# Hybrid SSM and sparse-attention block with MLP, prompt and sample tokens

A Trainium2 kernel in Tile, and a series of changes to it. Each change is traced through the code, then its result is given.

The kernel normalises prompt, meta and sample tokens, projects them through `w_in` with operands split into high and low float32r parts, and parks intermediates in DRAM tiles such as `d_x`, `d_bc`, `d_z` and `d_y`. The SSM part runs four groups: generators in the `Pipe` objects `conv` and `scan` advance one segment per `push`, oldest unit first, so that convolution tiles, sample states and chunks interleave in the code. Attention over selected keys, the output projections and the MLP follow, with TensorE products accumulating in eight PSUM banks shared by the tags `w`, `a` and `s`. Pools give each tag a fixed number of slots, and the dependencies recorded in code order supply all semaphores between engines and DMAs.

## The inputs

The reference program's inputs, by name, type and shape:

~~~text
x_prompt: float32 [1, 512, 1024]
x_sample: float32 [8, 8, 1024]
cache_k: float32 [1, 80, 128, 4, 64]
cache_v: float32 [1, 80, 128, 4, 64]
cache_kidx: float32 [1, 80, 128, 64]
state_ssm: float32 [1, 8, 32, 64, 128]
state_conv: float32 [1, 8, 3, 3072]
page_table: int32 [8, 8]
meta_tokens: float32 [16, 1024]
norm1_w: float32 [1, 1024]
w_in: float32 [1, 1024, 9320]
conv_w: float32 [1, 4, 3072]
conv_b: float32 [1, 3072]
dt_bias: float32 [1, 32]
a_log: float32 [1, 32]
d_skip: float32 [1, 32]
ssm_norm_w: float32 [1, 2048]
w_ssm_proj: float32 [1, 2048, 1024]
w_attn_proj: float32 [1, 1024, 1024]
w_out: float32 [1, 1024, 1024]
norm2_w: float32 [1, 1024]
w_up: float32 [1, 1024, 4096]
w_down: float32 [1, 4096, 1024]
final_norm_w: float32 [1024]
~~~

## The kernel

This version passes the check below. Parts that the changes do not touch are left out, as marked.

~~~python
from contextlib import ExitStack
import numpy as np
import concourse.bass as bass
import concourse.tile as tile
from concourse import mybir
from concourse._compat import with_exitstack
FT = mybir.dt.float32
FR = mybir.dt.float32r
BF = mybir.dt.bfloat16
I32 = mybir.dt.int32
AF = mybir.ActivationFunctionType
OP = mybir.AluOpType
AX = mybir.AxisListType.X
D, KD = 1024, 8
NP, NS, NM = 512, 64, 16
NT, NQ = 592, 576
HT, HQ = 296, 288
C_Z, C_X, C_DT, C_Q, C_K, C_QI, C_KI, C_GS, C_GA = 0, 2048, 5120, 5152, 6176, 6688, 7200, 7272, 8296
EPS = 1e-6
BIG = 1.0e30
NEG = -3.0e38
MARK = -3.3e38
TOP_P, TOP_S = 128, 256
LT = [144, 272, 400, 528]
LO = [0, 144, 416, 816]
CONSTS = {}
# ... lines 27 to 56 left out
CST = _consts()
@with_exitstack
def body(ctx, tc, a, o):
    nc = tc.nc
    SB, PS, DR = bass.MemoryType.SB, bass.MemoryType.PSUM, bass.MemoryType.DRAM
    act, dve, pool, pe, sy = nc.scalar, nc.vector, nc.gpsimd, nc.tensor, nc.sync
    WB = (2, 3)
    cp = ctx.enter_context(tc.tile_pool(name="cp", bufs=1))
    wp = ctx.enter_context(tc.tile_pool(name="wp", bufs=WB[1]))
    psp = ctx.enter_context(tc.tile_pool(name="psp", bufs=1, space=PS))
    drp = ctx.enter_context(tc.tile_pool(name="drp", bufs=1, space=DR))
    PSB = {"w": 2, "a": 3, "s": 3}
    def pst(tag):
        return psp.tile([128, 512], FT, tag=tag, name=tag, bufs=PSB[tag])
    class Pipe:
        def __init__(self):
            self.live = []
        def push(self, unit=None):
            if unit is not None:
                self.live.append(unit)
            self.live = [u for u in self.live if next(u, self) is not self]
        def run(self, units=()):
            for u in units:
                self.push(u)
            while self.live:
                self.push()
    alt = [0]
    def mis():
        alt[0] += 1
        return pst("as"[alt[0] % 2])
    def flat(t):
        return t.rearrange("p a b -> p (a b)")
    KEPT = CONSTS["in32"][1]
    cst = [cp.tile([128, KEPT], FT, name="cst")]
    def K(n):
        s, e = CONSTS[n]
        return cst[0][:, s:e] if e <= KEPT else cst[1][:, s - KEPT:e - KEPT]
    idf, tri = K("ident"), K("tri")
    def split(raw, hi, lo, lo_eng=None):
        act.activation(hi, raw, AF.Copy)
        (lo_eng or pool).tensor_tensor(lo, raw, hi.bitcast(FT), op=OP.subtract)
    def weights(parts, at=None):
        raw = wp.tile([128, 8, 128], FT, tag="wr", name="wr", bufs=WB[0])
        lo, hi = [(at[0] if at else wp).tile([128, 8, 128], FR, tag=n, name=n, bufs=at[2] if at else WB[1])
                  for n in (at[1] if at else ("wl", "wh"))]
        for sel, src in parts:
            sy.dma_start(sel(raw), src)
        split(raw, hi, lo)
        return hi, lo
    def block(src, r0, c0, kt=8):
        return src[r0:r0 + 128 * kt, c0:c0 + 128].rearrange("(k p) c -> p k c", p=128)
    def whole(src, r0, c0):
        return weights([(lambda r: r, block(src, r0, c0))])
    def mm3(ps, w, xh, xl, c0, c1):
        hi, lo = w
        for k in range(8):
            for i, (p, q) in enumerate(((hi, xh), (hi, xl), (lo, xh))):
                x = q[k] if isinstance(q, list) else q[:, k, :]
                pe.matmul(ps[:, :c1 - c0], p[:, k, :], x[:, c0:c1], start=(k == 0 and i == 0), stop=(k == 7 and i == 2))
    w_in = a["w_in"][0]
    def rows(src, n):
        return bass.AP(tensor=src.tensor, offset=src.offset, ap=[[0, 128], [1, n]])
    def rstd_of(dst, ssq, n, cols, p=128):
        dve.tensor_scalar(dst, ssq, 1.0 / n, EPS, op0=OP.mult, op1=OP.add)
        pool.tensor_tensor(dst, dst, K("half")[:p, :cols], op=OP.pow)
    u_stack = ctx.enter_context(ExitStack())
    up = u_stack.enter_context(tc.tile_pool(name="up", bufs=1, side="right"))
    pf = u_stack.enter_context(tc.tile_pool(name="pf", bufs=1, side="right"))
    a_stack = ctx.enter_context(ExitStack())
    ap_ = a_stack.enter_context(tc.tile_pool(name="ap", bufs=1))
    KT = ap_.tile([128, 2, NT], FT, name="KT")
    Vt = ap_.tile([128, 6, 256], FT, name="Vt")
    am = ap_.tile([128, 1344], FT, name="am")
    scs = pf.tile([128, 1032], FT, name="scs")
    uh = up.tile([128, KD, NT], FR, name="uh")
    ul = up.tile([128, KD, NT], FR, name="ul")
    scT = pf.tile([128, 24, 24], FT, name="scT")
    cwT = pf.tile([128, 120], FT, name="cwT")
    nwT = pf.tile([128, 16], FT, name="nwT")
    xp, xs, meta = a["x_prompt"][0], a["x_sample"].rearrange("b s d -> (b s) d"), a["meta_tokens"]
    p0_stack = ctx.enter_context(ExitStack())
    p0 = p0_stack.enter_context(tc.tile_pool(name="p0", bufs=1))
    def load_x(t, dst):
        if t < 4:
            sy.dma_start(dst, xp[128 * t:128 * t + 128])
        else:
            sy.dma_start(dst[0:64], xs)
    wrow = p0.tile([128, D], FT, name="w1row")
    xts = []
    for t in range(5):
        xt = p0.tile([128, D], FT, tag="xt", name="xt", bufs=5)
# ... lines 148 to 157 left out
    ssq = p0.tile([128, 5], FT, name="ssq1")
    rs = p0.tile([128, 5], FT, name="rs1")
    for t in range(5):
        n = 128 if t < 4 else 80
        xt = xts[t]
        jk = p0.tile([128, D], FT, tag="jk", name="jk", bufs=2)
        act.activation(jk[:n], xt[:n], AF.Square, accum_out=ssq[:n, t:t + 1])
        rstd_of(rs[:n, t:t + 1], ssq[:n, t:t + 1], D, 1, n)
        xn = p0.tile([128, D], FT, tag="jk", name="xn", bufs=2)
# ... lines 167 to 176 left out
    cwr = p0.tile([128, 128], FT, name="cwr")
# ... lines 178 to 182 left out
    nwr = p0.tile([16, 128], FT, name="nwr")
# ... lines 184 to 187 left out
    scr = p0.tile([24, 3072], FT, name="scr")
# ... lines 189 to 195 left out
    def pieces(n):
        return [(c, min(c + 512, n)) for c in range(0, n, 512)]
    d_g = drp.tile([2, 8, 128, NQ], FT, name="d_g")
    d_ma = drp.tile([8, 128, NQ], FT, name="d_ma")
    d_q = drp.tile([8, 128, NQ], FT, name="d_q")
    d_x = drp.tile([NT, 2048], FT, name="d_x")
    d_b = drp.tile([NT, 512], FT, name="d_b")
    d_bc = drp.tile([8, 128, NT], FT, name="d_bc")
    d_z = drp.tile([16, 128, NQ], FT, name="d_z")
    d_y = drp.tile([16, 128, NQ], FT, name="d_y")
    d_ac = drp.tile([32, 640], FT, name="d_ac")
    d_ec = drp.tile([32, 640], FT, name="d_ec")
    d_xd = drp.tile([16, 128, NT], FT, name="d_xd")
    d_wi = drp.tile([8, 8, 8], FT, name="d_wi")
    d_ms = drp.tile([128, 1088], FT, name="d_ms")
    def inproj(parts, n=HT, w=None):
        w = w or weights(parts)
        out = []
        for h in range(2):
            ps = pst("w")
            mm3(ps, w, uh, ul, h * n, h * n + n)
            out.append(ps)
        return out
    def in_cols(c0):
        return [(lambda r: r, block(w_in, 0, c0))]
    def timed(dst, ps, n=128):
        act.activation(dst[:, 16:312], ps[0][:n, 0:296], AF.Copy)
        act.activation(dst[:, 312:528], ps[1][:n, 0:216], AF.Copy)
        act.activation(dst[:, 0:16], ps[1][:n, 280:296], AF.Copy)
        act.activation(dst[:, 528:592], ps[1][:n, 216:280], AF.Copy)
    def plain(dst, ps, n=HT, func=AF.Copy, scale=1.0):
        for h in range(2):
            act.activation(dst[:, h * n:(h + 1) * n], ps[h][:, :n], func, scale=scale)
    idx = cp.tile([128, 8], I32, name="idx")
    idx2 = cp.tile([128, 8, 2], I32, name="idx2")
    dts = pf.tile([128, 5, 32], FT, name="dts")
    acum = pf.tile([128, 5, 32], FT, name="acum")
    wdt = pf.tile([128, 5, 32], FT, name="wdt")
    elast = pf.tile([128, 4, 32], FT, name="elast")
    elc = pf.tile([128, 16, 8], FT, name="elc")
    dsc = pf.tile([128, 16], FT, name="dsc")
# ... lines 237 to 239 left out
    wds = pf.tile([96, 2, 32], FT, name="wds")
    with tc.tile_pool(name="p1", bufs=1) as p1:
        cst.append(p1.tile([128, CST.shape[1] - KEPT], FT, name="cst1"))
        sy.dma_start(cst[1], a["cst"][:, KEPT:])
        sm_tok = p1.tile([128, 5, 128], FT, name="sm_tok")
        smT = p1.tile([128, NT], FT, name="smT")
        plain(smT, inproj(None, w=w0))
        kiT = p1.tile([128, NT], FT, name="kiT")
# ... lines 248 to 264 left out
        qS = p1.tile([128, 8, NP], FR, name="qS")
        qis = p1.tile([128, 4, NS], FT, name="qis")
# ... lines 267 to 275 left out
        kS = p1.tile([128, 528], FR, name="kS")
        kL = p1.tile([128, 528], FR, name="kL")
        split(kiT[:, 0:528], kS, kL)
        pt = p1.tile([128, 64], I32, name="pt")
        ptf = p1.tile([128, 8, 8], FT, name="ptf")
        ptx = p1.tile([128, 8], FT, name="ptx")
# ... lines 282 to 289 left out
        wis = p1.tile([128, 4, 8], FT, name="wis")
        dve.tensor_scalar(wis, sm_tok[:, 0:4, 64:72], 8 ** -0.5, None, op0=OP.mult)
        for t in range(4):
            L = LT[t]
            sc = am[:, LO[t]:LO[t] + L]
            for h in range(8):
                lq = qS[:, h, 128 * t:128 * t + 128]
                r = p1.tile([128, 528], FT, tag="ri", name="ri", bufs=2)
# ... lines 298 to 307 left out
        QIz = p1.tile([128, 4, 128], FT, name="QIz")
# ... lines 309 to 314 left out
        wr4 = p1.tile([128, 4], FT, name="wr4")
# ... lines 316 to 319 left out
        def idx_unit(pr):
            kiP = p1.tile([128, 1032], FT, tag="kiP", name="kiP", bufs=2)
            kg = p1.tile([128, 8, 2, 64], FT, tag="kg", name="kg", bufs=2)
            for b2 in range(2):
                b = 2 * pr + b2
                kr = p1.tile([128, 512], FT, tag="kr", name="kr", bufs=2)
# ... lines 326 to 340 left out
            r = p1.tile([128, 1032], FT, tag="rs", name="rs_", bufs=4)
# ... lines 342 to 353 left out
        m8 = p1.tile([128, 4, 8], FT, name="m8")
# ... lines 355 to 361 left out
        brow = p1.tile([128, 2, 32], FT, name="brow")
        sy.dma_start(brow[:, 0, :], rows(a["dt_bias"], 32))
        sy.dma_start(brow[:, 1, :], rows(a["a_log"], 32))
        X = p1.tile([128, 5, 32], FT, name="X")
        dve.tensor_tensor(X, sm_tok[:, :, 96:128], brow[:, 0:1, :].to_broadcast([128, 5, 32]), op=OP.add)
        e_ = p1.tile([128, 5, 32], FT, name="e_")
        act.activation(e_, X, AF.Abs)
        act.activation(e_, e_, AF.Exp, scale=-1.0)
        s_ = p1.tile([128, 5, 32], FT, name="s_")
        w_ = p1.tile([128, 5, 32], FT, name="w_")
        q_ = p1.tile([128, 5, 32], FT, name="q_")
# ... lines 373 to 380 left out
        dve.tensor_scalar(X, X, 0.0, None, op0=OP.max)
        dve.scalar_tensor_tensor(dts, q_, 2.0, X, op0=OP.mult, op1=OP.add)
        an = p1.tile([128, 32], FT, name="an")
        act.activation(an, brow[:, 1, :], AF.Exp)
        aa = p1.tile([128, 5, 32], FT, name="aa")
        dve.scalar_tensor_tensor(aa, dts, -1.0, an[:, None, :].to_broadcast([128, 5, 32]), op0=OP.mult, op1=OP.mult)
        ps = mis()
        pe.matmul(ps[:, 0:128], tri, aa[:, 0:4, :], start=True, stop=True)
        pe.matmul(ps[:, 128:160], K("tri4"), aa[:, 4, :], start=True, stop=True)
        pe.matmul(ps[:, 160:288], K("ones"), aa[:, 0:4, :], start=True, stop=True)
        pe.matmul(ps[:, 288:320], K("blk4"), aa[:, 4, :], start=True, stop=True)
        dve.tensor_copy(flat(acum), ps[:, 0:160])
        act.activation(flat(elast), ps[:, 160:288], AF.Exp)
        dve.tensor_tensor(flat(wdt), ps[:, 160:320], flat(acum), op=OP.subtract)
        act.activation(wdt, wdt, AF.Exp)
        dve.tensor_tensor(wdt, wdt, dts, op=OP.mult)
        acT = p1.tile([32, 640], FT, name="acT")
        ps = mis()
        for t in range(4):
            pe.matmul(ps[:32, 128 * t:128 * t + 128], aa[:, t, :], tri, start=True, stop=True)
        act.activation(acT[:, 0:512], ps[:32, :], AF.Copy)
        ps = mis()
        pe.matmul(ps[:32, 0:128], aa[:, 4, :], K("tri4"), start=True, stop=True)
        dve.tensor_copy(acT[:, 512:640], ps[:32, 0:128])
        sy.dma_start(d_ac, acT)
        act.activation(acT, acT, AF.Exp)
        sy.dma_start(d_ec, acT)
        ps = mis()
        pe.matmul(ps[:32, 0:8], aa[:64, 4, :], K("in8")[:64], start=True, stop=True)
        el = p1.tile([32, 8], FT, name="el")
        act.activation(el, ps[:32, 0:8], AF.Exp)
        elm = p1.tile([32, 16, 8], FT, name="elm")
# ... lines 413 to 421 left out
        for ct in range(4):
            if ct >= 2:
                kvT.append(pf.tile([128, 619], FT, tag="fc", name="vT", bufs=2)[:, :NT])
            timed(kvT[ct], inproj(in_cols(C_K + 128 * ct)))
        for kt in range(6):
# ... lines 427 to 430 left out
            ko = flat(pf.tile([128, 5, 128], FT, tag="zk", name="ko", bufs=2))[:, 0:256]
# ... lines 432 to 436 left out
        for kp in range(8):
# ... lines 438 to 444 left out
            qs = pf.tile([128, 619], FT, tag="fr", name="qs", bufs=3)[:, :NQ]
            plain(qs, ps, HQ)
            sy.dma_start(d_q[kp], qs)
    def top_s():
        m8 = pf.tile([128, 8], FT, name="m8s")
        for i in range(TOP_S // 8):
            dve.max(m8, scs)
            dve.match_replace(scs, m8, scs, MARK)
            if i % 2:
                yield
        nm = pf.tile([128, 8], FT, name="nm")
        nm2 = pf.tile([128, 8, 8], FT, name="nm2")
        dve.tensor_scalar(nm, scs[:, 1024:1032], MARK, None, op0=OP.not_equal)
        dve.tensor_tensor(nm2, nm[:, None, :].to_broadcast([128, 8, 8]),
                          K("off8")[:, :, None].to_broadcast([128, 8, 8]), op=OP.max)
        dve.tensor_scalar(flat(nm2), flat(nm2), -BIG, None, op0=OP.mult)
        dve.tensor_scalar(scs[:, 0:1024], scs[:, 0:1024], MARK, -BIG, op0=OP.not_equal, op1=OP.mult)
        sy.dma_start(d_ms[:, 0:1024], scs[:, 0:1024])
        sy.dma_start(d_ms[:, 1024:1088], flat(nm2))
    def gate(gt, m):
        ps = inproj(in_cols((C_GS, C_GA)[gt] + 128 * m), n=HQ)
        tg = pf.tile([128, 619], FT, tag="fr", name="tg", bufs=3)[:, :NQ]
        plain(tg, ps, HQ, AF.Tanh, 0.5)
        sy.dma_start(d_g[gt, m], tg)
    def z_tile(j):
        ps = inproj(in_cols(C_Z + 128 * j), n=HQ)
        yield
        zt = pf.tile([128, 619], FT, tag="fz", name="zt", bufs=2)[:, :NQ]
        zl = pf.tile([128, 619], FT, tag="fz", name="zl", bufs=2)[:, :NQ]
        plain(zt, ps, HQ, AF.Tanh, 0.5)
        plain(zl, ps, HQ, AF.Copy, 0.5)
        dve.scalar_tensor_tensor(zt, zt, 1.0, zl, op0=OP.add, op1=OP.mult)
        sy.dma_start(d_z[j], zt)
    def conv_tile(ct):
        ps = inproj(in_cols(C_X + 128 * ct))
        yield
        rb = pf.tile([128, 619], FT, tag="fr", name="rb", bufs=3)
# ... lines 482 to 488 left out
        r27 = pf.tile([128, 27], FT, tag="r27", name="r27", bufs=2)
# ... lines 490 to 493 left out
        ro = pf.tile([27, 128], FT, tag="ro", name="ro", bufs=2)
# ... lines 495 to 497 left out
        ca = pf.tile([128, 619], FT, tag="fc", name="ca", bufs=2)
# ... lines 499 to 503 left out
        th = pf.tile([128, 619], FT, tag="fh", name="th", bufs=2)
# ... lines 505 to 515 left out
        if ct < 20:
            tk = pf.tile([128, 5, 128], FT, tag="zk", name="tk", bufs=2)
# ... lines 518 to 528 left out
    with tc.tile_pool(name="p3", bufs=1, reuse_waits="tile") as p3, \
            tc.tile_pool(name="p3s", bufs=1, reuse_waits="tile") as p3s:
        def bc8(v, n=128):
            return v[:, :, None].to_broadcast([n, 8, 64])
        def h8(v):
            return v.rearrange("p (h c) -> p h c", h=8)
        class G:
            pass
        def start(g):
            G.BT = p3.tile([128, NT], FT, tag="BT", name="BT", bufs=2)
            G.CT = p3.tile([128, NT], FT, tag="CT", name="CT", bufs=2)
            sy.dma_start(G.BT, d_bc[g])
            sy.dma_start(G.CT, d_bc[4 + g])
            gc = slice(512 * g, 512 * g + 512)
            g8 = slice(8 * g, 8 * g + 8)
            G.xt4 = p3s.tile([128, 512], FT, tag="xt4", name="xt4", bufs=1)
            sy.dma_start(G.xt4[:80], d_x[512:592, gc])
            G.Bm = p3s.tile([80, 128], FT, tag="Bm", name="Bm", bufs=1)
            sy.dma_start(G.Bm[64:80], d_b[576:592, 128 * g:128 * g + 128])
            pool.tensor_tensor(h8(G.xt4[64:80]), h8(G.xt4[64:80]), bc8(wdt[64:80, 4, g8], 16), op=OP.mult)
            xb = p3s.tile([96, 2, 512], FT, tag="sT", name="xb", bufs=1)
            Bb = p3s.tile([96, 2, 128], FT, tag="Bb", name="Bb", bufs=1)
            for q in range(2):
                r0 = 512 + 32 * q
                for r in range(3):
                    sy.dma_start(xb[32 * r:32 * r + 32, q, :], d_x[r0:r0 + 32, gc])
                    sy.dma_start(Bb[32 * r:32 * r + 32, q, :], d_b[r0:r0 + 32, 128 * g:128 * g + 128])
            for q in range(2):
                pool.tensor_tensor(h8(xb[:, q, :]), h8(xb[:, q, :]), bc8(wds[:, q, g8], 96), op=OP.mult)
            G.xr = p3s.tile([96, 2, 512], FR, tag="xr", name="xr", bufs=1)
            Bs = p3s.tile([96, 2, 128], FR, tag="Bs", name="Bs", bufs=1)
            for dst, src, lo in ((G.xr, xb, 32), (Bs, Bb, 64)):
                act.copy(dst, src)
                dve.tensor_tensor(dst[lo:lo + 32], src[lo:lo + 32], dst[lo:lo + 32].bitcast(FT), op=OP.subtract)
            G.Bz = p3s.tile([96, 2, 4, 128], FR, tag="Bz", name="Bz", bufs=1)
            for q in range(2):
                pool.tensor_tensor(G.Bz[:, q], Bs[:, q, None, :].bitcast(FT).to_broadcast([96, 4, 128]),
                                   K("in32")[:96, :, None].to_broadcast([96, 4, 128]), op=OP.mult)
            G.yi4 = p3s.tile([128, 4, 64], FT, tag="yi4", name="yi4", bufs=1)
        def load_c(g, c):
            xt = p3.tile([128, 512], FT, tag="xt", name="xt", bufs=3)
            Bt = p3.tile([128, 128], FT, tag="Bt", name="Bt", bufs=3)
            sy.dma_start(xt, d_x[128 * c:128 * c + 128, 512 * g:512 * g + 512])
            sy.dma_start(Bt, d_b[128 * c:128 * c + 128, 128 * g:128 * g + 128])
            return xt, Bt
        def weigh(g, v, dst, xt, n):
            pool.tensor_tensor(h8(dst[:n]), h8(xt[:n]), bc8(v[0][:n, v[1], 8 * g:8 * g + 8], n), op=OP.mult)
        def states(g, i):
            st = p3s.tile([128, 8, 128], FT, tag="st", name="st", bufs=2)
            r0 = 512 * g + 128 * i
            sy.dma_start(st, a["state_ssm"][0].rearrange("b h p n -> (h p) b n")[r0:r0 + 128])
            sT = p3s.tile([128, 8, 128], FT, tag="sT", name="sT", bufs=1)
            for q in range(2):
                pt_ = pst("a")
                pv = pt_.rearrange("p (k n) -> p k n", k=4)
                for b in range(4):
                    pe.transpose(pv[:, b, :], st[:, 4 * q + b, :], idf)
                act.copy(sT[:, 4 * q:4 * q + 4, :], pv)
            pool.tensor_tensor(st, st, elc[:, 4 * g + i, :, None].to_broadcast([128, 8, 128]), op=OP.mult)
            xr, Bz, CT, yi4 = G.xr, G.Bz, G.CT, G.yi4
            yield
            pj = pst("a")
            for b in range(8):
                q, r = divmod(b, 4)
                pe.matmul(pj[32 * r:32 * r + 32, 128 * q:128 * q + 128], CT[:, 8 * b:8 * b + 32], sT[:, b, :],
                          start=True, stop=True)
            yo = p3s.tile([128, 2, 128], FT, tag="yo", name="yo", bufs=2)
            act.copy(yo, pj[:, 0:256].rearrange("p (q n) -> p q n", q=2))
            for q in range(2):
                pn = pst("s")
                pe.matmul(pn, xr[:, q, 128 * i:128 * i + 128], Bz[:, q], start=True, stop=True)
                sv = st[:, 4 * q:4 * q + 4, :].rearrange("p b n -> p (b n)")
                dve.tensor_tensor(sv, sv, pn, op=OP.add)
            sy.dma_start(o[10][0].rearrange("b h p n -> (h p) b n")[r0:r0 + 128], st)
            yield
            ps = pst("a")
            for q in range(2):
                pe.transpose(ps[:, 128 * q:128 * q + 128], yo[:, q, :], idf)
            act.copy(yi4[:, i, :].rearrange("p (b s) -> p b s", s=8),
                     ps[:, 0:256].rearrange("p (b x) -> p b x", x=32)[:, :, 0:8])
        def chunk(g, c):
            g8 = slice(8 * g, 8 * g + 8)
            n = 128 if c < 4 else 64
            c0 = 80 + 128 * c if c < 4 else 0
            BT, CT, yi4 = G.BT, G.CT, G.yi4
            xt, Bt = load_c(g, c) if c < 4 else (G.xt4, None)
            g4 = slice(4 * g, 4 * g + 4)
            sz, xd, EB = [p3.tile([128, 4, 128], FT, tag=x, name=x, bufs=2) for x in ("sz", "xd", "EB")]
            sy.dma_start(sz[:, :, :n], d_z[g4, :, 128 * c:128 * c + n].rearrange("k p n -> p k n"))
            sy.dma_start(xd[:, :, :n], d_xd[g4, :, c0:c0 + n].rearrange("k p n -> p k n"))
            for e in range(2):
                src = d_ec[g8, 128 * c:128 * c + n].rearrange("(i e) n -> e i n", e=2)[e]
                sy.dma_start(EB[64 * e:64 * e + 64, :, :n], src[None].to_broadcast([64, 4, n]))
            bcs = []
            for q in range(2):
                bc = p3.tile([128, 4, 128], FT, tag="bc", name="bc", bufs=4)
                bcs.append(bc)
                h0 = 8 * g + 4 * q
                sy.dma_start(bc[:n, :, :n], d_ac[None, h0:h0 + 4, 128 * c:128 * c + n].to_broadcast([n, 4, n]))
                for i in range(4):
                    act.activation(bc[:n, i, :n], bc[:n, i, :n], AF.Relu, scale=-1.0,
                                   bias=acum[:n, c, h0 + i:h0 + i + 1])
                act.activation(bc[:n, :, :n], bc[:n, :, :n], AF.Exp, scale=-1.0)
            msk = tri if c < 4 else K("tri4")
            ps = pst("a")
            pe.matmul(ps[:n, :n], BT[:, c0:c0 + n], CT[:, c0:c0 + n], start=True, stop=True)
            cb = p3.tile([128, 128], FT, tag="cb", name="cb", bufs=2)
            dve.tensor_tensor(cb[:n, :n], ps[:n, :n], msk[:n, :n], op=OP.mult)
            yield
            py = pst("s")
            for hh in range(8):
                mt = bcs[hh // 4][:n, hh % 4, :n]
                dve.scalar_tensor_tensor(mt, mt, dts[:n, c, 8 * g + hh:8 * g + hh + 1], cb[:n, :n], op0=OP.mult, op1=OP.mult)
                pe.matmul(py[64 * (hh % 2):64 * (hh % 2) + 64, 128 * (hh // 2):128 * (hh // 2) + n],
                          xt[:n, 64 * hh:64 * hh + 64], mt, start=True, stop=True)
            if c == 4:
                hT = p3.tile([128, 512], FT, tag="hT", name="hT", bufs=2)
                ps = pst("s")
                pe.matmul(ps, G.Bm[64:80], xt[64:80], start=True, stop=True)
                act.copy(hT, ps)
                G.hT = hT
                pi = yi4
            else:
                pi = pst("s")
                for i in range(4):
                    pe.matmul(pi[:, 128 * i:128 * i + 128], G.hT[:, 128 * i:128 * i + 128], CT[:, c0:c0 + n], start=True, stop=True)
                pi = pi.rearrange("p (k n) -> p k n", k=4)
            py = py.rearrange("p (k n) -> p k n", k=4)
            y1 = p3.tile([128, 4, 128], FT, tag="y1", name="y1", bufs=3)
# ... lines 658 to 660 left out
            if c < 4:
                xw = p3.tile([128, 512], FT, tag="xw", name="xw", bufs=2)
# ... lines 663 to 665 left out
                hn = p3.tile([128, 512], FT, tag="hT", name="hn", bufs=2)
# ... lines 667 to 675 left out
            hT = G.hT
            yield
            ps = pst("a")
            pe.matmul(ps[:n, 0:1], sq[:, 0, :n], K("ones")[:, 0:1], start=True, stop=True)
            ss = p3.tile([128, 1], FT, tag="ss", name="ss", bufs=2)
            rstd_of(ss[:n], ps[:n, 0:1], 512, 1, n)
            rd = p3.tile([128, 128], FT, tag="rd", name="rd", bufs=2)
            dve.tensor_scalar(rd[:n, :n], idf[:n, :n], ss[:n], None, op0=OP.mult)
            yield
            rr = pst("a")
            pe.matmul(rr[:, :n], K("ones")[:n], rd[:n, :n], start=True, stop=True)
            for i in range(4):
                dve.scalar_tensor_tensor(y1[:, i, :n], y1[:, i, :n], nwT[:, 4 * g + i:4 * g + i + 1], rr[:, :n],
                                         op0=OP.mult, op1=OP.mult)
            sy.dma_start(d_y[g4, :, 128 * c:128 * c + n].rearrange("k p n -> p k n"), yv)
            if c == 3:
                ps = pst("a")
                pv = ps.rearrange("p (k n) -> p k n", k=4)
                for i in range(4):
                    pe.transpose(pv[:, i, :], hT[:, 128 * i:128 * i + 128], idf)
                ho = p3.tile([128, 4, 128], FT, tag="y1", name="ho", bufs=3)
                act.copy(ho, pv)
                sy.dma_start(o[5][0, 0].rearrange("h p n -> (h p) n")[512 * g:512 * g + 512].rearrange("(i q) n -> q i n", q=128), ho)
        conv, scan = Pipe(), Pipe()
        def conv_units(g):
            c = [conv_tile(ct) for ct in (16 + g, 20 + g, 4 * g, 4 * g + 1, 4 * g + 2, 4 * g + 3)]
            z = [z_tile(4 * g + j) for j in range(4)]
            return [c[0], c[1], z[0], c[2], z[1], c[3], z[2], c[4], z[3], c[5]]
        tops = top_s()
        for u in conv_units(0):
            conv.push(u)
            next(tops, None)
        conv.run()
        for g in range(4):
            nxt = conv_units(g + 1) if g < 3 else []
            start(g)
            for j in range(9):
                scan.push(states(g, j) if j < 4 else chunk(g, (4, 0, 1, 2, 3)[j - 4]))
                next(tops, None)
                for _ in range(1 if j else 2):
                    if nxt:
                        conv.push(nxt.pop(0))
            conv.run()
        scan.run()
    for gt in (0, 1):
        for m in range(8):
# ... lines 722 to 724 left out
    p4m = y_stack.enter_context(tc.tile_pool(name="p4m", bufs=1, reuse_waits="tile", side="right"))
    ms = p4m.tile([128, 8, NQ], FT, name="ms")
    yp = y_stack.enter_context(tc.tile_pool(name="yp", bufs=1, reuse_waits="tile", side="right"))
    yah = yp.tile([128, 8, NQ], FR, name="yah")
    yal = yp.tile([128, 8, NQ], FR, name="yal")
    with tc.tile_pool(name="p2s", bufs=1, reuse_waits="tile") as p2, \
            tc.tile_pool(name="p2k", bufs=1, reuse_waits="tile") as p2k:
        qTs = p2.tile([128, 8, 64], FT, name="qTs")
        sy.dma_start(qTs, d_q[:, :, 512:576].rearrange("k p n -> p k n"))
        QZs = [p2.tile([128, 2, 64], FT, name=f"QZ{i}") for i in range(2)]
# ... lines 735 to 738 left out
        def sample(b):
            QZ = QZs[b % 2]
# ... lines 741 to 746 left out
            for lst, name, src in ((Kg, "Kg", krows), (Vg, "Vg", vrows)):
                for q in range(2):
                    lst.append(p2k.tile([128, 1024], FT, tag=name, name=name, bufs=4 if name == "Kg" else 2))
                    pool.indirect_dma_start(out=lst[q], out_offset=None, in_=src,
                                            in_offset=bass.IndirectOffsetOnAxis(ap=idx2[:, b, q:q + 1], axis=0))
            P = p2.tile([128, 1088], FT, tag="P", name="P", bufs=3)
# ... lines 753 to 755 left out
            KcT = p2.tile([128, 2, 1024], FT, tag="KcT", name="KcT", bufs=2)
# ... lines 757 to 765 left out
            mx = p2.tile([128, 12], FT, tag="mxs", name="mxs", bufs=2)
# ... lines 767 to 777 left out
            PTs = p2.tile([128, 9, 128], FT, tag="PTs", name="PTs", bufs=1)
# ... lines 779 to 798 left out
            on = p2.tile([128, 128], FT, tag="on", name="on", bufs=2)
# ... lines 800 to 812 left out
    p4s = p4s_stack.enter_context(tc.tile_pool(name="p4s", bufs=1, reuse_waits="tile", side="right"))
    with tc.tile_pool(name="p2h", bufs=1, reuse_waits="tile", side="right") as p2h, \
            tc.tile_pool(name="p2r", bufs=1, reuse_waits="tile") as p2r, \
            tc.tile_pool(name="p2q", bufs=1, reuse_waits="tile") as p2q, \
            tc.tile_pool(name="p2", bufs=1, reuse_waits="tile") as p2:
        KS = p2h.tile([128, 4, 528], FR, name="KS")
        KL = p2h.tile([128, 4, 528], FR, name="KL")
# ... lines 820 to 826 left out
        VZr = p2h.tile([32, 256], FT, name="VZr")
# ... lines 828 to 830 left out
        def query(t, hp, gp):
            L, nk = LT[t], t + 1
            if hp == 0 and gp == 0:
# ... lines 834 to 837 left out
                T.VZ = p2h.tile([96, 256], FR, tag="VZ", name="VZ", bufs=2)
# ... lines 839 to 841 left out
            VZ = T.VZ
            if gp == 0:
                R2 = p2r.tile([128, 4, 2, 128], FT, tag="R2", name="R2", bufs=2)
                T.QS = p2r.tile([128, 4, 2, 128], FR, tag="QS", name="QS", bufs=2)
# ... lines 846 to 853 left out
            QS = T.QS
            at = am[:, LO[t]:LO[t] + L]
            cuts = [(0, L)] if L <= 512 else [(0, 400), (400, L)]
            PT = p2.tile([128, 2, 4, 2, 128], FT, tag="PT", name="PT", bufs=2)
            PR = p2.tile([96, 256], FR, tag="PR", name="PR", bufs=2)
            for g in range(2):
                P2 = p2q.tile([128, 2, 528], FT, tag="P", name="P2", bufs=3)
                mx = p2q.tile([128, 2, 6], FT, tag="mx", name="mx", bufs=4)
                for e in range(2):
                    lq = QS[:, 2 * gp + g, e, :]
                    for i, (c0, c1) in enumerate(cuts):
                        v = pst("s")[:, :c1 - c0]
                        pe.matmul(v, lq, KS[:, 2 * hp + e, c0:c1], start=True, stop=False)
                        pe.matmul(v, lq, KL[:, 2 * hp + e, c0:c1], start=False, stop=True)
                        dve.tensor_tensor_reduce(P2[:, e, c0:c1], v, at[:, c0:c1], 1.0, NEG, OP.add, OP.max,
                                                 accum_out=mx[:, e, i:i + 1])
                    dve.tensor_scalar(mx[:, e, 2:3], mx[:, e, 0:1], mx[:, e, len(cuts) - 1:len(cuts)], -0.125, op0=OP.max, op1=OP.mult)
                    act.activation(P2[:, e, :L], P2[:, e, :L], AF.Exp, scale=0.125, bias=mx[:, e, 2:3],
                                   accum_out=mx[:, e, 3:4])
                dve.reciprocal(mx[:, :, 4:5], mx[:, :, 3:4])
                tl = p2q.tile([128, 32], FT, tag="tl", name="tl", bufs=3)
                tv = tl.rearrange("p (e n) -> p e n", e=2)
                pool.tensor_tensor(tv, P2[:, :, 128 * nk:L], mx[:, :, 4:5].to_broadcast([128, 2, 16]), op=OP.mult)
                ts = p2q.tile([128, 3, 32], FR, tag="ts", name="ts", bufs=3)
                for i in range(2):
                    pool.tensor_copy(ts[:, i, :], tl)
                pool.tensor_tensor(ts[:, 2, :], tl, ts[:, 0, :].bitcast(FT), op=OP.subtract)
                for e in range(2):
                    dve.tensor_scalar(P2[:, e, :128 * nk], P2[:, e, :128 * nk], mx[:, e, 4:5], None, op0=OP.mult)
                yield
                for e in range(2):
                    ps = pst("a")
                    pv = ps.rearrange("p (k n) -> p k n", k=4)
                    for j in range(nk):
                        pe.transpose(pv[:, j, :], P2[:, e, 128 * j:128 * j + 128], idf)
                    (act.copy if e else dve.tensor_copy)(PT[:, e, :nk, g, :], pv[:, :nk, :])
                pr_ = pst("a")
                pe.transpose(pr_[:96, 0:128], flat(ts).bitcast(FT), idf)
                act.copy(PR[:, 128 * g:128 * g + 128], pr_[:96, 0:128])
            yield
            py = pst("s")
            for j in range(nk):
                for e in range(2):
                    kv = 64 * (2 * hp + e)
# ... lines 898 to 905 left out
    HALVES = ((0, HQ), (HQ, NQ))
    PARTS = ((0, 256), (256, NQ))
    w_s, w_a = a["w_ssm_proj"][0], a["w_attn_proj"][0]
    for q in range(4):
        ysh, ysl = [], []
        for k in range(4 * q, 4 * q + 4):
            yw = p4s.tile([128, NQ], FT, tag="yw", name="yw", bufs=2)
            sy.dma_start(yw, d_y[k])
            ysh.append(p4s.tile([128, NQ], FR, tag="ysh", name="ysh", bufs=6))
            ysl.append(p4s.tile([128, NQ], FR, tag="ysl", name="ysl", bufs=6))
            split(yw, ysh[-1], ysl[-1], (pool, dve)[k % 2])
        for m in range(8):
# ... lines 918 to 922 left out
            if q == 3:
                tg = p4s.tile([128, NQ], FT, tag="tg", name="tgs", bufs=1)
# ... lines 925 to 940 left out
    p4a = p4a_stack.enter_context(tc.tile_pool(name="p4a", bufs=1, reuse_waits="tile"))
    mgh = p4a.tile([128, 8, NQ + NS], FR, name="mgh")
    mgl = p4a.tile([128, 8, NP], FR, name="mgl")
    def rest(hi, lo, c0, c1):
        return [(lo[:, c0:min(c1, NP)], c0, min(c1, NP))] + ([(hi[:, NQ:NQ + NS], NP, NQ)] if c1 == NQ else [])
    for m in range(8):
# ... lines 947 to 953 left out
        tg = p4a.tile([128, NQ], FT, tag="tga", name="tga", bufs=2)
# ... lines 955 to 965 left out
    p4 = ctx.enter_context(tc.tile_pool(name="p4", bufs=1, reuse_waits="tile", side="right"))
    h2 = p4.tile([128, 5, D], FT, name="h2")
    ys = o[1].rearrange("b s d -> (b s) d")
    ORDER = (4, 0, 1, 2, 3)
# ... lines 970 to 972 left out
    p4w = ctx.enter_context(tc.tile_pool(name="p4w", bufs=1, reuse_waits="tile", side="right"))
    def row_weights(src, r0, n, at=(p4w, ("dl", "dh"), 7)):
        return [[flat(x) for x in weights([(flat, src[r0 + 128 * k:r0 + 128 * k + 128, :])], at)] for k in range(n)]
    wo = row_weights(a["w_out"][0], 0, 4)
    def norm_rows(name):
        row = p4.tile([128, D], FT, tag="wrow", name="wrow", bufs=1)
        sy.dma_start(row, rows(a[name], D))
        return row
    ssq = p4.tile([128, 12], FT, name="ssq2")
    rs = p4.tile([128, 10], FT, name="rs2")
    u2h = p4.tile([128, 8, NQ], FR, name="u2h")
    u2l = p4.tile([128, 8, NQ], FR, name="u2l")
    def row_norm(t, i):
        n = 128 if t < 4 else 64
        src = h2[:n, t, :]
        if t == 4:
            other = p4.tile([128, D], FT, tag="jk", name="other", bufs=2)[:64]
            sy.dma_start(other, h2[64:128, 4, :])
            dve.tensor_tensor(src, src, other, op=OP.add)
        jk = p4.tile([128, D], FT, tag="jk", name="jk", bufs=2)[:n]
        act.activation(jk, src, AF.Square, accum_out=ssq[:n, i:i + 1])
        rstd_of(rs[:n, i:i + 1], ssq[:n, i:i + 1], D, 1, n)
        return src, rs[:n, i:i + 1]
    nb = [0]
    def norm2(t):
        src, r = row_norm(t, t)
        n = 128 if t < 4 else 64
        xn = p4.tile([128, D], FT, tag="jk", name="xn2", bufs=2)[:n]
        dve.scalar_tensor_tensor(xn, src, r, wrow[:n], op0=OP.mult, op1=OP.mult)
        if t == 4:
            pool.memset(h2[64:128, 4, :], 0.0)
        return lambda: turn2(t, xn, n)
    def turn2(t, xn, n):
        m = 512 // n
        for q in range(8 // m):
            nb[0] += 1
            pv = pst("aw"[nb[0] % 2]).rearrange("p (k n) -> p k n", n=n)
            for i in range(m):
                k = m * q + i
                pe.transpose(pv[:, i, :], xn[:, 128 * k:128 * k + 128], idf[:n, :n])
            h_ = u2h[:, m * q:m * q + m, 128 * t:128 * t + n]
            act.activation(h_, pv, AF.Copy)
            dve.tensor_tensor(u2l[:, m * q:m * q + m, 128 * t:128 * t + n], pv, h_.bitcast(FT), op=OP.subtract)
    def final(t):
        src, r = row_norm(t, 5 + t)
        n = 128 if t < 4 else 64
        y = p4.tile([128, D], FT, tag="jk", name="yrow", bufs=2)[:n]
        for c in range(2):
            cc = slice(512 * c, 512 * c + 512)
            dve.scalar_tensor_tensor(y[:, cc], src[:, cc], r, frow[:n, cc], op0=OP.mult, op1=OP.mult)
        sy.dma_start(o[0][0, 128 * t:128 * t + 128] if t < 4 else ys, y)
    def last(t):
        y, sq = h2[:, ORDER[0], :], h2[:, ORDER[1], :]
        for i, (c0, c1) in enumerate(PIECES):
            act.activation(sq[:, :c1 - c0], h2[:, t, c0:c1], AF.Square, accum_out=ssq[:, 9 + i:10 + i])
            pool.tensor_tensor(y[:, c0:c1], h2[:, t, c0:c1], frow[:, c0:c1], op=OP.mult)
        dve.tensor_reduce(ssq[:, 8:9], ssq[:, 9:12], axis=AX, op=OP.add)
        rstd_of(rs[:, 8:9], ssq[:, 8:9], D, 1)
        for c in range(2):
            cc = slice(512 * c, 512 * c + 512)
            dve.tensor_scalar(y[:, cc], y[:, cc], rs[:, 8:9], None, op0=OP.mult)
            sy.dma_start(o[0][0, 128 * t:128 * t + 128, cc], y[:, cc])
    PIECES = ((0, 512), (512, 768), (768, 1024))
    def add_product(t, xh, xl, ws, cuts=((0, 512), (512, 1024))):
        tok = slice(128 * t, 128 * t + 128)
        for c0, c1 in cuts:
            cc = slice(c0, c1)
            ps = pst("s")[:, :c1 - c0]
            for k, (wh, wl) in enumerate(ws):
                if t < 4:
                    terms = (xh[k][:, tok], wh), (xl[k][:, tok], wh), (xh[k][:, tok], wl)
                else:
                    terms = (xh[k][:, tok], wh), (xh[k][:, tok], wl)
                for i, (x, w) in enumerate(terms):
                    pe.matmul(ps, x, w[:, cc], start=(k == 0 and i == 0),
                              stop=(k == len(ws) - 1 and i == len(terms) - 1))
            dve.tensor_tensor(h2[:, t, cc], h2[:, t, cc], ps, op=OP.add)
    wrow = norm_rows("norm2_w")
    turns = []
    for q in range(2):
        ws = row_weights(a["w_out"][0], 512, 4) if q else wo
        for t in ORDER:
            add_product(t, [mgh[:, 4 * q + k, :] for k in range(4)], [mgl[:, 4 * q + k, :] for k in range(4)], ws)
            if q == 1:
                turns.append(norm2(t))
                if t in (0, 1, 2):
                    turns.pop(0)()
    frow = norm_rows("final_norm_w")
    p4a_stack.close()
    p5 = ctx.enter_context(tc.tile_pool(name="p5", bufs=1, reuse_waits="tile"))
    def up(w, f, hh, hl, c0, c1):
        ps = pst("a")
        mm3(ps, w, u2h, u2l, c0, c1)
        r = p5.tile([128, 320], FT, tag="r", name="r", bufs=3)[:, :c1 - c0]
        act.activation(r, ps[:, :c1 - c0], AF.Relu)
        dve.tensor_tensor(r, r, r, op=OP.mult)
        act.activation(hh[f][:, c0:c1], r, AF.Copy)
        for dst, e0, e1 in rest(hh[f], hl[f], c0, c1):
            dve.tensor_tensor(dst, r[:, e0 - c0:e1 - c0], hh[f][:, e0:e1].bitcast(FT), op=OP.subtract)
    def ups(s, ws=None):
        hh = [p5.tile([128, NQ + NS], FR, tag="hh", name="hh", bufs=9) for _ in range(4)]
        hl = [p5.tile([128, NP], FR, tag="hl", name="hl", bufs=9) for _ in range(4)]
        def w_up(f):
            return whole(a["w_up"][0], 0, 512 * s + 128 * f)
# ... lines 1077 to 1102 left out
_INS = ['x_prompt', 'x_sample', 'cache_k', 'cache_v', 'cache_kidx', 'state_ssm', 'state_conv', 'page_table',
        'meta_tokens', 'norm1_w', 'w_in', 'conv_w', 'conv_b', 'dt_bias', 'a_log', 'd_skip', 'ssm_norm_w',
        'w_ssm_proj', 'w_attn_proj', 'w_out', 'norm2_w', 'w_up', 'w_down', 'final_norm_w']
_OUTS = [(1, 512, 1024), (8, 8, 1024), (1, 1, 528, 4, 64), (1, 1, 528, 4, 64), (1, 1, 528, 64), (1, 1, 32, 64, 128),
         (1, 1, 3, 3072), (1, 8, 8, 4, 64), (1, 8, 8, 4, 64), (1, 8, 8, 64), (1, 8, 32, 64, 128), (1, 8, 3, 3072)]
def kernel(**inputs):
# ... lines 1109 to 1113 left out
    for name in _INS + ["cst"]:
        a = CST if name == "cst" else np.ascontiguousarray(inputs[name])
        arrays[f"in_{name}_dram"] = a
        args[name] = nc.dram_tensor(f"in_{name}_dram", a.shape, mybir.dt.from_np(a.dtype), kind="ExternalInput").ap()
    outs = [nc.dram_tensor(f"out_{i}_dram", s, FT, kind="ExternalOutput").ap() for i, s in enumerate(_OUTS)]
# ... lines 1119 to 1123 left out
~~~

## The check

Each version is built for the chip and then run in the instruction-level simulator with its race detector on. The run must end, and the outputs must be finite and agree with the reference within bounds. A version can fail by a data race (a PSUM bank conflict among them), a semaphore race, a deadlock, NaN or inf, wrong values, a read of memory that it has not written, or a refusal by the build. The simulator fills memory that was never written with NaN and refuses most reads of bytes that still belong to an earlier tile. Tile gives a tile its slot at its first write; tiles of one tag take their slots in the order in which the code first writes them, while other ready work may be reordered; a deadlock over slots is found when the kernel is built.

## Change 1, to the kernel above

~~~diff
--- before.py
+++ after.py
@@ -637,10 +637,8 @@
             yield
             py = pst("s")
             for hh in range(8):
-                mt = bcs[hh // 4][:n, hh % 4, :n]
-                dve.scalar_tensor_tensor(mt, mt, dts[:n, c, 8 * g + hh:8 * g + hh + 1], cb[:n, :n], op0=OP.mult, op1=OP.mult)
                 pe.matmul(py[64 * (hh % 2):64 * (hh % 2) + 64, 128 * (hh // 2):128 * (hh // 2) + n],
-                          xt[:n, 64 * hh:64 * hh + 64], mt, start=True, stop=True)
+                          xt[:n, 64 * hh:64 * hh + 64], bcs[hh // 4][:n, hh % 4, :n], start=True, stop=True)
             if c == 4:
                 hT = p3.tile([128, 512], FT, tag="hT", name="hT", bufs=2)
                 ps = pst("s")
~~~

The change removes the in-place `dve.scalar_tensor_tensor` on each `mt` slice in `chunk`, so the matmuls into `py` take the `bcs` slices directly. Two things are to be checked: whether the `bcs` slices already carry the `dts` factor and the masked product `cb` when `py` is formed, and whether `cb`, still written from `ps`, gives its two slots back for later chunks.

Each `bc` in `bcs` is loaded from `d_ac`, passed through `AF.Relu` with `scale=-1.0` and bias `acum`, then through `AF.Exp` with `scale=-1.0`. Row s, column t thus holds exp(-relu(acum_s - acum_t)), a decay and nothing else. The masked product of `BT` and `CT` exists only in `cb`, and `dts` is in neither the slice nor `xt[:n]`; the removed `dve.scalar_tensor_tensor` was the line that multiplied both into the slice.

`aa` is never positive, so within a prompt chunk `acum` falls with time. For t earlier than s the relu gives 0 and the slice holds 1, where `msk` would have put 0. The matmuls into `py` therefore sum `xt` over all n tokens, future ones at full weight, with no `dts` and no B·C factor.

`cb` is written by its `dve.tensor_tensor` and then has no reader, so its release depends on that write alone and the two slots rotate freely. The build and the run proceed, but `py`, the within-chunk part of y that reaches `d_y` and `w_ssm_proj`, is wrong for prompt and sample tokens.

Verdict: it gives wrong values.

Result: the version gave wrong values.

~~~text
output 0 (1, 512, 1024): relative error 2.572e-01 (under 2e-2 is asked for); farthest at (0, 19, 447): 22.960081100463867 for 64.1382827758789
output 1 (8, 8, 1024): relative error 1.747e-01 (under 2e-2 is asked for); farthest at (5, 2, 498): 8.690542221069336 for -13.137505531311035
output 2 (1, 1, 528, 4, 64): relative error 4.867e-07 (under 2e-2 is asked for); farthest at (0, 0, 383, 1, 9): 3.303327798843384 for 3.303323268890381
output 3 (1, 1, 528, 4, 64): relative error 4.889e-07 (under 2e-2 is asked for); farthest at (0, 0, 382, 3, 16): -1.5230143070220947 for -1.5230190753936768
output 4 (1, 1, 528, 64): relative error 4.838e-07 (under 2e-2 is asked for); farthest at (0, 0, 119, 33): -0.8209187388420105 for -0.8209223747253418
[cut]
~~~

## Change 2, to the kernel above

~~~diff
--- before.py
+++ after.py
@@ -393,7 +393,7 @@
         act.activation(flat(elast), ps[:, 160:288], AF.Exp)
         dve.tensor_tensor(flat(wdt), ps[:, 160:320], flat(acum), op=OP.subtract)
         act.activation(wdt, wdt, AF.Exp)
-        dve.tensor_tensor(wdt, wdt, dts, op=OP.mult)
+        dve.tensor_tensor(wdt[:, 4, :], wdt[:, 4, :], dts[:, 4, :], op=OP.mult)
         acT = p1.tile([32, 640], FT, name="acT")
         ps = mis()
         for t in range(4):
@@ -574,18 +574,20 @@
         def weigh(g, v, dst, xt, n):
             pool.tensor_tensor(h8(dst[:n]), h8(xt[:n]), bc8(v[0][:n, v[1], 8 * g:8 * g + 8], n), op=OP.mult)
         def states(g, i):
-            st = p3s.tile([128, 8, 128], FT, tag="st", name="st", bufs=2)
             r0 = 512 * g + 128 * i
-            sy.dma_start(st, a["state_ssm"][0].rearrange("b h p n -> (h p) b n")[r0:r0 + 128])
+            st = [p3s.tile([128, 4, 128], FT, tag="st", name="st", bufs=5) for _ in range(2)]
+            for q in range(2):
+                sy.dma_start(st[q], a["state_ssm"][0].rearrange("b h p n -> (h p) b n")[r0:r0 + 128, 4 * q:4 * q + 4])
+            xr, Bz, CT, yi4 = G.xr, G.Bz, G.CT, G.yi4
+            yield
             sT = p3s.tile([128, 8, 128], FT, tag="sT", name="sT", bufs=1)
             for q in range(2):
                 pt_ = pst("a")
                 pv = pt_.rearrange("p (k n) -> p k n", k=4)
                 for b in range(4):
-                    pe.transpose(pv[:, b, :], st[:, 4 * q + b, :], idf)
+                    pe.transpose(pv[:, b, :], st[q][:, b, :], idf)
                 act.copy(sT[:, 4 * q:4 * q + 4, :], pv)
-            pool.tensor_tensor(st, st, elc[:, 4 * g + i, :, None].to_broadcast([128, 8, 128]), op=OP.mult)
-            xr, Bz, CT, yi4 = G.xr, G.Bz, G.CT, G.yi4
+                pool.tensor_tensor(st[q], st[q], elc[:, 4 * g + i, 4 * q:4 * q + 4, None].to_broadcast([128, 4, 128]), op=OP.mult)
             yield
             pj = pst("a")
             for b in range(8):
@@ -597,9 +599,9 @@
             for q in range(2):
                 pn = pst("s")
                 pe.matmul(pn, xr[:, q, 128 * i:128 * i + 128], Bz[:, q], start=True, stop=True)
-                sv = st[:, 4 * q:4 * q + 4, :].rearrange("p b n -> p (b n)")
+                sv = flat(st[q])
                 dve.tensor_tensor(sv, sv, pn, op=OP.add)
-            sy.dma_start(o[10][0].rearrange("b h p n -> (h p) b n")[r0:r0 + 128], st)
+                sy.dma_start(o[10][0].rearrange("b h p n -> (h p) b n")[r0:r0 + 128, 4 * q:4 * q + 4], st[q])
             yield
             ps = pst("a")
             for q in range(2):
@@ -632,15 +634,16 @@
             msk = tri if c < 4 else K("tri4")
             ps = pst("a")
             pe.matmul(ps[:n, :n], BT[:, c0:c0 + n], CT[:, c0:c0 + n], start=True, stop=True)
-            cb = p3.tile([128, 128], FT, tag="cb", name="cb", bufs=2)
+            cb = p3.tile([128, 128], FT, tag="cb", name="cb", bufs=3)
             dve.tensor_tensor(cb[:n, :n], ps[:n, :n], msk[:n, :n], op=OP.mult)
+            weigh(g, (dts, c), xt, xt, n)
+            for bc in bcs:
+                dve.tensor_tensor(bc[:n, :, :n], bc[:n, :, :n], cb[:n, None, :n].to_broadcast([n, 4, n]), op=OP.mult)
             yield
             py = pst("s")
             for hh in range(8):
-                mt = bcs[hh // 4][:n, hh % 4, :n]
-                dve.scalar_tensor_tensor(mt, mt, dts[:n, c, 8 * g + hh:8 * g + hh + 1], cb[:n, :n], op0=OP.mult, op1=OP.mult)
                 pe.matmul(py[64 * (hh % 2):64 * (hh % 2) + 64, 128 * (hh // 2):128 * (hh // 2) + n],
-                          xt[:n, 64 * hh:64 * hh + 64], mt, start=True, stop=True)
+                          xt[:n, 64 * hh:64 * hh + 64], bcs[hh // 4][:n, hh % 4, :n], start=True, stop=True)
             if c == 4:
                 hT = p3.tile([128, 512], FT, tag="hT", name="hT", bufs=2)
                 ps = pst("s")
@@ -679,7 +682,7 @@
             pe.matmul(ps[:n, 0:1], sq[:, 0, :n], K("ones")[:, 0:1], start=True, stop=True)
             ss = p3.tile([128, 1], FT, tag="ss", name="ss", bufs=2)
             rstd_of(ss[:n], ps[:n, 0:1], 512, 1, n)
-            rd = p3.tile([128, 128], FT, tag="rd", name="rd", bufs=2)
+            rd = p3.tile([128, 128], FT, tag="cb", name="rd", bufs=3)
             dve.tensor_scalar(rd[:n, :n], idf[:n, :n], ss[:n], None, op0=OP.mult)
             yield
             rr = pst("a")
~~~

The change moves the `dts` factor from `mt` and `wdt` onto `xt`, puts `rd` under tag `cb`, splits `st` into halves, and adds a `yield` after their loads in `states`. Two things are to be checked: whether `dts` enters every product formed from `xt` exactly once, and whether `states(g, 3)` writes its part of `yi4` before `chunk(g, 4)` reads it.

`weigh(g, (dts, c), xt, xt, n)` puts `dts` on rows 0 to n-1 of `xt`, and the `py` matmuls pair it with slices that hold decay times `cb`. For c = 4, n is 64, so rows 64:80 of `G.xt4` carry only the `wdt[64:80, 4, g8]` weight from `start`, and `wdt[:, 4, :]` keeps its `dts`. For c below 4, `wdt` gives the factor up and `xt` brings it. It enters once each time.

`push` advances every live unit by one segment, oldest first. `states` now has three `yield`s, so `states(g, 3)`, pushed at j = 3, runs its segments at pushes 3, 4, 5 and 6, and the fourth holds `act.copy(yi4[:, i, :]`. `chunk(g, 4)` is pushed at j = 4; its second segment, with `pi = yi4`, runs at push 5.

At push 5 slices 0 to 2 of `yi4` are written, while slice 3 is written one push later. Dependencies follow code order, so nothing moves that write ahead of the read. In group 0 the read meets bytes that `yi4` never wrote and that an earlier tile left behind. A chip would put them into the sample rows.

Verdict: it reads memory that it has not written, or goes out of bounds.

Result: the version read memory that it had not written, or went out of bounds.

~~~text
RuntimeError: Attempt to read data for sbuf tensor yi4_2922 (id: 274) accessed memory that's potentially conflicting with
  - rs__932 (line 341, id: 116)
~~~

## Change 3, to the kernel above

~~~diff
--- before.py
+++ after.py
@@ -393,7 +393,7 @@
         act.activation(flat(elast), ps[:, 160:288], AF.Exp)
         dve.tensor_tensor(flat(wdt), ps[:, 160:320], flat(acum), op=OP.subtract)
         act.activation(wdt, wdt, AF.Exp)
-        dve.tensor_tensor(wdt, wdt, dts, op=OP.mult)
+        dve.tensor_tensor(wdt[:, 4, :], wdt[:, 4, :], dts[:, 4, :], op=OP.mult)
         acT = p1.tile([32, 640], FT, name="acT")
         ps = mis()
         for t in range(4):
@@ -565,6 +565,7 @@
                 pool.tensor_tensor(G.Bz[:, q], Bs[:, q, None, :].bitcast(FT).to_broadcast([96, 4, 128]),
                                    K("in32")[:96, :, None].to_broadcast([96, 4, 128]), op=OP.mult)
             G.yi4 = p3s.tile([128, 4, 64], FT, tag="yi4", name="yi4", bufs=1)
+            G.st = load_s(g, 0)
         def load_c(g, c):
             xt = p3.tile([128, 512], FT, tag="xt", name="xt", bufs=3)
             Bt = p3.tile([128, 128], FT, tag="Bt", name="Bt", bufs=3)
@@ -573,19 +574,25 @@
             return xt, Bt
         def weigh(g, v, dst, xt, n):
             pool.tensor_tensor(h8(dst[:n]), h8(xt[:n]), bc8(v[0][:n, v[1], 8 * g:8 * g + 8], n), op=OP.mult)
+        def load_s(g, i):
+            st = [p3s.tile([128, 4, 128], FT, tag="st", name="st", bufs=5) for _ in range(2)]
+            for q in range(2):
+                sy.dma_start(st[q], a["state_ssm"][0].rearrange("b h p n -> (h p) b n")[512 * g + 128 * i:512 * g + 128 * i + 128, 4 * q:4 * q + 4])
+            return st
         def states(g, i):
-            st = p3s.tile([128, 8, 128], FT, tag="st", name="st", bufs=2)
             r0 = 512 * g + 128 * i
-            sy.dma_start(st, a["state_ssm"][0].rearrange("b h p n -> (h p) b n")[r0:r0 + 128])
+            st = G.st
+            if i < 3:
+                G.st = load_s(g, i + 1)
+            xr, Bz, CT, yi4 = G.xr, G.Bz, G.CT, G.yi4
             sT = p3s.tile([128, 8, 128], FT, tag="sT", name="sT", bufs=1)
             for q in range(2):
                 pt_ = pst("a")
                 pv = pt_.rearrange("p (k n) -> p k n", k=4)
                 for b in range(4):
-                    pe.transpose(pv[:, b, :], st[:, 4 * q + b, :], idf)
+                    pe.transpose(pv[:, b, :], st[q][:, b, :], idf)
                 act.copy(sT[:, 4 * q:4 * q + 4, :], pv)
-            pool.tensor_tensor(st, st, elc[:, 4 * g + i, :, None].to_broadcast([128, 8, 128]), op=OP.mult)
-            xr, Bz, CT, yi4 = G.xr, G.Bz, G.CT, G.yi4
+                pool.tensor_tensor(st[q], st[q], elc[:, 4 * g + i, 4 * q:4 * q + 4, None].to_broadcast([128, 4, 128]), op=OP.mult)
             yield
             pj = pst("a")
             for b in range(8):
@@ -597,9 +604,9 @@
             for q in range(2):
                 pn = pst("s")
                 pe.matmul(pn, xr[:, q, 128 * i:128 * i + 128], Bz[:, q], start=True, stop=True)
-                sv = st[:, 4 * q:4 * q + 4, :].rearrange("p b n -> p (b n)")
+                sv = flat(st[q])
                 dve.tensor_tensor(sv, sv, pn, op=OP.add)
-            sy.dma_start(o[10][0].rearrange("b h p n -> (h p) b n")[r0:r0 + 128], st)
+                sy.dma_start(o[10][0].rearrange("b h p n -> (h p) b n")[r0:r0 + 128, 4 * q:4 * q + 4], st[q])
             yield
             ps = pst("a")
             for q in range(2):
@@ -632,15 +639,16 @@
             msk = tri if c < 4 else K("tri4")
             ps = pst("a")
             pe.matmul(ps[:n, :n], BT[:, c0:c0 + n], CT[:, c0:c0 + n], start=True, stop=True)
-            cb = p3.tile([128, 128], FT, tag="cb", name="cb", bufs=2)
+            cb = p3.tile([128, 128], FT, tag="cb", name="cb", bufs=3)
             dve.tensor_tensor(cb[:n, :n], ps[:n, :n], msk[:n, :n], op=OP.mult)
+            weigh(g, (dts, c), xt, xt, n)
+            for bc in bcs:
+                dve.tensor_tensor(bc[:n, :, :n], bc[:n, :, :n], cb[:n, None, :n].to_broadcast([n, 4, n]), op=OP.mult)
             yield
             py = pst("s")
             for hh in range(8):
-                mt = bcs[hh // 4][:n, hh % 4, :n]
-                dve.scalar_tensor_tensor(mt, mt, dts[:n, c, 8 * g + hh:8 * g + hh + 1], cb[:n, :n], op0=OP.mult, op1=OP.mult)
                 pe.matmul(py[64 * (hh % 2):64 * (hh % 2) + 64, 128 * (hh // 2):128 * (hh // 2) + n],
-                          xt[:n, 64 * hh:64 * hh + 64], mt, start=True, stop=True)
+                          xt[:n, 64 * hh:64 * hh + 64], bcs[hh // 4][:n, hh % 4, :n], start=True, stop=True)
             if c == 4:
                 hT = p3.tile([128, 512], FT, tag="hT", name="hT", bufs=2)
                 ps = pst("s")
@@ -679,7 +687,7 @@
             pe.matmul(ps[:n, 0:1], sq[:, 0, :n], K("ones")[:, 0:1], start=True, stop=True)
             ss = p3.tile([128, 1], FT, tag="ss", name="ss", bufs=2)
             rstd_of(ss[:n], ps[:n, 0:1], 512, 1, n)
-            rd = p3.tile([128, 128], FT, tag="rd", name="rd", bufs=2)
+            rd = p3.tile([128, 128], FT, tag="cb", name="rd", bufs=3)
             dve.tensor_scalar(rd[:n, :n], idf[:n, :n], ss[:n], None, op0=OP.mult)
             yield
             rr = pst("a")
~~~

The change moves the `dts` factor onto `xt`, puts `rd` under tag `cb`, splits `st` into halves, and loads them one `states` unit ahead through `load_s` and `G.st`. Two things are to be checked: whether the five `st` slots free in time for each prefetched half, and whether `dts` enters both `py` and the state update through `xw` exactly once.

Number the `st` halves of a group: state i owns halves 2i and 2i+1. For i below 3, `states(g, i)` first calls `load_s(g, i + 1)`, which writes halves 2i+2 and 2i+3. With five slots these need halves 2i-3 and 2i-2, of states i-2 and i-1. The last use of a half is its store to `o[10]`, in the second segment of its state. State i-1 runs that segment no later than the push of state i's first, and ahead of it, because `push` goes oldest first. The wait is thus always on a store already in the code, and no circle forms. `start(g + 1)` takes halves 8 and 9, which need 3 and 4, stored by push 3. Under tag `cb`, each `cb` is last read in the segment that writes it, and each `rd` by the `rr` matmul in the next push, ahead of that push's own `rd` and `cb`, so its three slots also wait only on reads already in the code.

`py` multiplies `xt`, weighted once by `weigh(g, (dts, c), xt, xt, n)`, with slices holding decay times `cb`. `wdt[:, 0:4, :]` is now the bare decay, and `xw` is allocated after that `weigh`, so its `dts` comes from `xt` alone. For c = 4, `weigh` stops at row 64; rows 64:80 take theirs from `wdt[:, 4, :]`, which keeps it.

Verdict: it passes the check.

Result: the version passed the check.

## Change 4, to the kernel above

~~~diff
--- before.py
+++ after.py
@@ -1033,11 +1033,12 @@
             dve.tensor_scalar(y[:, cc], y[:, cc], rs[:, 8:9], None, op0=OP.mult)
             sy.dma_start(o[0][0, 128 * t:128 * t + 128, cc], y[:, cc])
     PIECES = ((0, 512), (512, 768), (768, 1024))
-    def add_product(t, xh, xl, ws, cuts=((0, 512), (512, 1024))):
+    def add_product(t, xh, xl, ws, cuts=((0, 512), (512, 1024)), banks="s"):
         tok = slice(128 * t, 128 * t + 128)
         for c0, c1 in cuts:
             cc = slice(c0, c1)
-            ps = pst("s")[:, :c1 - c0]
+            nb[0] += 1
+            ps = pst(banks[nb[0] % len(banks)])[:, :c1 - c0]
             for k, (wh, wl) in enumerate(ws):
                 if t < 4:
                     terms = (xh[k][:, tok], wh), (xl[k][:, tok], wh), (xh[k][:, tok], wl)
@@ -1052,7 +1053,7 @@
     for q in range(2):
         ws = row_weights(a["w_out"][0], 512, 4) if q else wo
         for t in ORDER:
-            add_product(t, [mgh[:, 4 * q + k, :] for k in range(4)], [mgl[:, 4 * q + k, :] for k in range(4)], ws)
+            add_product(t, [mgh[:, 4 * q + k, :] for k in range(4)], [mgl[:, 4 * q + k, :] for k in range(4)], ws, banks="sa")
             if q == 1:
                 turns.append(norm2(t))
                 if t in (0, 1, 2):
~~~

The change gives `add_product` a `banks` argument and lets the `w_out` products alternate between PSUM tags `s` and `a` by the counter `nb`. Two things are to be checked: whether every `ps` tile is drained by its add into `h2` before its slot is needed again, and whether sharing `nb` with `turn2` leaves each transpose group reading its own tile.

In `add_product` each cut makes one `ps`, fills it with 12 matmuls, or 8 for t = 4, from `start` to `stop`, and reads it in `dve.tensor_tensor(h2[:, t, cc], h2[:, t, cc], ps, op=OP.add)`. That add is its last use and stands before the next `pst` call. Tags `s` and `a` have three slots each and `w` two, eight tiles of 512 fp32, one bank apiece. `turn2` likewise reads its tile to the end before the next `pst` call, so a later tile of either tag waits only on reads already in the code. The PSUM page of the Trainium skill says that a `first_mm` matmul clears bits only in its own bank, so groups under the two tags do not disturb each other.

`turn2` raises `nb[0]` and at once calls `pst("aw"[nb[0] % 2])`, inside the loop over q. The extra counts from `add_product` change only which tag is picked. The tile returned is new and is held in the local `pv` through its transposes, the `act.activation` and the subtraction. The lambda from `norm2` keeps `t`, `xn` and `n`, no PSUM tile. With the default `banks="s"` the index is always 0.

Verdict: it passes the check.

Result: the version passed the check.
